# Opening of the first mixer: constant operands for the PE warm-up, a split first projection step over the z banks, and reordered startup work on ScalarE and VectorE

A Trainium2 kernel in Tile, reviewed for correctness before it was run.

## The reference

~~~python
import jax, jax.numpy as jnp
from jax import lax
import numpy as np
D_MODEL = 1024
BATCH = 1
SEQ = 512
DEPTH = 2
EPS = 1e-6
CONV_WIDTH = 3
A_HEADS = 8
A_HEAD_DIM = 64
A_WIDTH = A_HEADS * A_HEAD_DIM
POOL_WINDOWS = (2, 4, 8, 16)
B_GROUPS = len(POOL_WINDOWS)
B_GROUP_DIM = 128
B_WIDTH = B_GROUPS * B_GROUP_DIM
EVEN_IN = 3 * A_WIDTH + B_WIDTH
EVEN_MIX = A_WIDTH + B_WIDTH
CHUNK = 128
C_HEADS = 8
C_HEAD_DIM = 128
C_WIDTH = C_HEADS * C_HEAD_DIM
D_FF = 2816
N_EVEN = (DEPTH + 1) // 2
N_ODD = DEPTH // 2
kernel_name = "hybrid_conv_pool_sgu_trunk"
def rms_norm(x, g):
    x32 = x.astype(jnp.float32)
    y = x32 * lax.rsqrt(jnp.mean(x32 * x32, axis=-1, keepdims=True) + EPS)
    return y.astype(x.dtype) * g
def causal_dwconv3(x, w):
    s = x.shape[1]
    xp = jnp.pad(x, ((0, 0), (CONV_WIDTH - 1, 0), (0, 0)))
    y = xp[:, 0:s] * w[0]
    for k in range(1, CONV_WIDTH):
        y = y + xp[:, k:k + s] * w[k]
    return y
def short_gated_conv(gate_b, gate_c, val, conv_w):
    return gate_b * causal_dwconv3(gate_c * val, conv_w)
def multiscale_pool(z, w_pool, pool_scale):
    b, s, _ = z.shape
    z32 = z.astype(jnp.float32).reshape(b, s, B_GROUPS, B_GROUP_DIM)
    cs = jnp.cumsum(z32, axis=1)
    pos = jnp.arange(1, s + 1, dtype=jnp.float32)[None, :, None]
    outs = []
    for g, w in enumerate(POOL_WINDOWS):
        csg = cs[:, :, g]
        shifted = jnp.pad(csg, ((0, 0), (w, 0), (0, 0)))[:, :s]
        count = jnp.minimum(pos, jnp.float32(w))
        outs.append((csg - shifted) / count - z32[:, :, g])
    pooled = jnp.stack(outs, axis=2).astype(z.dtype)
    mixed = jnp.einsum('bsgc,gcd->bsgd', pooled, w_pool)
    return mixed.reshape(b, s, B_WIDTH) * pool_scale
def chunked_spatial_gating(u, v, sgu_norm, w_spatial, b_spatial):
    b, s, _ = u.shape
    n = s // CHUNK
    vn = rms_norm(v, sgu_norm).reshape(b, n, CHUNK, C_HEADS, C_HEAD_DIM)
    mask = jnp.tril(jnp.ones((CHUNK, CHUNK), dtype=w_spatial.dtype))
    ws = w_spatial * mask
    gate = jnp.einsum('hts,bnshc->bnthc', ws, vn) + b_spatial.T[None, None, :, :, None]
    return u * gate.reshape(b, s, C_WIDTH)
def gated_conv_ffn(x, w_gate, w_up, conv_w, conv_b, w_down):
    g = jnp.einsum('bsd,df->bsf', x, w_gate)
    g = causal_dwconv3(g, conv_w) + conv_b
    up = jnp.einsum('bsd,df->bsf', x, w_up)
    return jnp.einsum('bsf,fd->bsd', jax.nn.silu(g) * up, w_down)
def setup_inputs(seed: int = 0) -> dict:
    key = jax.random.key(seed)
    ks = jax.random.split(key, 20)
    f32 = jnp.float32
    nrm = lambda k, shape, s: jax.random.normal(k, shape, f32) * s
    return {
        "x": nrm(ks[0], (BATCH, SEQ, D_MODEL), 1.0),
        "norm_mix": 1.0 + nrm(ks[1], (DEPTH, D_MODEL), 0.05),
        "norm_ffn": 1.0 + nrm(ks[2], (DEPTH, D_MODEL), 0.05),
        "final_norm": 1.0 + nrm(ks[3], (D_MODEL,), 0.05),
        "w_in_even": nrm(ks[4], (N_EVEN, D_MODEL, EVEN_IN), D_MODEL ** -0.5),
        "conv_a": nrm(ks[5], (N_EVEN, CONV_WIDTH, A_WIDTH), CONV_WIDTH ** -0.5),
        "w_pool": nrm(ks[6], (N_EVEN, B_GROUPS, B_GROUP_DIM, B_GROUP_DIM), B_GROUP_DIM ** -0.5),
        "pool_scale": 1.0 + nrm(ks[7], (N_EVEN, B_WIDTH), 0.1),
        "w_out_even": nrm(ks[8], (N_EVEN, EVEN_MIX, D_MODEL), EVEN_MIX ** -0.5),
        "w_in_odd": nrm(ks[9], (N_ODD, D_MODEL, 2 * C_WIDTH), D_MODEL ** -0.5),
        "sgu_norm": 1.0 + nrm(ks[10], (N_ODD, C_WIDTH), 0.05),
        "w_spatial": nrm(ks[11], (N_ODD, C_HEADS, CHUNK, CHUNK), CHUNK ** -0.5),
        "b_spatial": 1.0 + nrm(ks[12], (N_ODD, C_HEADS, CHUNK), 0.05),
        "w_out_odd": nrm(ks[13], (N_ODD, C_WIDTH, D_MODEL), C_WIDTH ** -0.5),
        "w_ffn_gate": nrm(ks[14], (DEPTH, D_MODEL, D_FF), D_MODEL ** -0.5),
        "w_ffn_up": nrm(ks[15], (DEPTH, D_MODEL, D_FF), D_MODEL ** -0.5),
        "conv_ffn": nrm(ks[16], (DEPTH, CONV_WIDTH, D_FF), CONV_WIDTH ** -0.5),
        "b_conv_ffn": nrm(ks[17], (DEPTH, D_FF), 0.02),
        "w_ffn_down": nrm(ks[18], (DEPTH, D_FF, D_MODEL), D_FF ** -0.5),
    }
def reference(x, norm_mix, norm_ffn, final_norm, w_in_even, conv_a, w_pool, pool_scale,
              w_out_even, w_in_odd, sgu_norm, w_spatial, b_spatial, w_out_odd,
              w_ffn_gate, w_ffn_up, conv_ffn, b_conv_ffn, w_ffn_down):
    h = x
    for layer in range(DEPTH):
        xn = rms_norm(h, norm_mix[layer])
        if layer % 2 == 0:
            i = layer // 2
            proj = jnp.einsum('bsd,de->bse', xn, w_in_even[i])
            a_b = proj[..., 0:A_WIDTH]
            a_c = proj[..., A_WIDTH:2 * A_WIDTH]
            a_v = proj[..., 2 * A_WIDTH:3 * A_WIDTH]
            z_b = proj[..., 3 * A_WIDTH:]
            y_a = short_gated_conv(a_b, a_c, a_v, conv_a[i])
            y_b = multiscale_pool(z_b, w_pool[i], pool_scale[i])
            mix = jnp.concatenate([y_a, y_b], axis=-1)
            h = h + jnp.einsum('bse,ed->bsd', mix, w_out_even[i])
        else:
            i = layer // 2
            proj = jax.nn.gelu(jnp.einsum('bsd,de->bse', xn, w_in_odd[i]), approximate=False)
            u = proj[..., :C_WIDTH]
            v = proj[..., C_WIDTH:]
            mix = chunked_spatial_gating(u, v, sgu_norm[i], w_spatial[i], b_spatial[i])
            h = h + jnp.einsum('bse,ed->bsd', mix, w_out_odd[i])
        hn = rms_norm(h, norm_ffn[layer])
        h = h + gated_conv_ffn(hn, w_ffn_gate[layer], w_ffn_up[layer], conv_ffn[layer],
                               b_conv_ffn[layer], w_ffn_down[layer])
    return rms_norm(h, final_norm)
_drawn_inputs = setup_inputs
def setup_inputs(seed=0):
    import zlib
    import numpy as np
    out = dict(_drawn_inputs(seed))
    spreads = {}
    factors = {'sgu_norm': 4.152, 'b_spatial': 2.868, 'b_conv_ffn': 5.152}
    for name, (base, spread) in spreads.items():
        noise = np.random.default_rng([zlib.crc32(name.encode()), seed]).standard_normal(out[name].shape)
        drawn = base * np.exp(spread * noise) if base else spread * noise
        out[name] = __import__('jax').numpy.asarray(drawn.astype(out[name].dtype))
    for name, factor in factors.items():
        out[name] = (out[name] * factor).astype(out[name].dtype)
    return out
~~~

## The kernel before

This version passed the check below.

Parts that the change does not touch are left out, as marked.

~~~python
from contextlib import ExitStack
import concourse.bass as bass
import concourse.tile as tile
from concourse import mybir
from concourse._compat import with_exitstack
from concourse.masks import make_identity
F32 = mybir.dt.float32
F32R = mybir.dt.float32r
BF16 = mybir.dt.bfloat16
AF = mybir.ActivationFunctionType
ALU = mybir.AluOpType
PSUM = bass.MemoryType.PSUM
P = 128
D = 1024
S = 512
NK = D // P
NT = S // P
FF = 2816
NF = FF // P
EPS = 1e-6
WINDOWS = (2, 4, 8, 16)
PAD = 16
WARM = (8, 512)
STAY = (3, 256)
LINE = 64
@with_exitstack
def tile_trunk(ctx: ExitStack, tc: tile.TileContext, x, norm_mix, norm_ffn, final_norm,
               w_in_even, conv_a, w_pool, pool_scale, w_out_even, w_in_odd, sgu_norm,
               w_spatial, b_spatial, w_out_odd, w_ffn_gate, w_ffn_up, conv_ffn,
               b_conv_ffn, w_ffn_down, out):
# ... lines 31 to 33 left out
    cp = ctx.enter_context(tc.tile_pool(name="cp", bufs=1))
    wp = ctx.enter_context(tc.tile_pool(name="wp", bufs=1))
    tp = ctx.enter_context(tc.tile_pool(name="tp", bufs=2))
    ps_mm = ctx.enter_context(tc.tile_pool(name="ps_mm", bufs=7, space=PSUM))
    ps_aux = ctx.enter_context(tc.tile_pool(name="ps_aux", bufs=1, space=PSUM))
    def mm_bank(name):
        return ps_mm.tile([P, 512], F32, tag="mm", name=name)
    def aux_bank(name):
        return ps_aux.tile([P, 512], F32, tag="aux", name=name)
    inorder = tc.keep_in_program_order
    idle = tp.tile([P, 512], BF16, tag="rstd", name="idle")
    nc.vector.memset(idle, 0.0)
    def keep_busy(bank, n, cols):
        for i in range(n):
            inorder(nc.tensor.matmul(bank[:, :cols], idle[:, :P], idle[:, :cols], start=i == 0,
                                     stop=i == n - 1))
    keep_busy(aux_bank("clock"), *WARM)
    ident = cp.tile([P, P], F32, name="ident")
    make_identity(nc, ident)
    small = cp.tile([P, LINE], F32, name="small")
    ones = small[:, :1]
    nc.gpsimd.memset(ones, 1.0)
    def params0():
        return params("0", [
            ("ca", conv_rows(conv_a[0]), 12), ("psc", rows_of(pool_scale[0]), 4),
            ("ffn", rows_of(norm_ffn[0]), NK), ("cf", conv_rows(conv_ffn[0]), 3 * NF),
            ("bf", rows_of(b_conv_ffn[0]), NF)])
    def params1(order):
        return params("1", [
            ("mix", rows_of(norm_mix[1]), NK), ("bsp", b_spatial[0], NK),
            ("ffn", rows_of(norm_ffn[1]), NK), ("cf", conv_rows(conv_ffn[1]), 3 * NF),
            ("bf", rows_of(b_conv_ffn[1]), NF)], order)
    def behind(ins, first):
        if first is not None:
            tc.add_manual_dep(ins.ins, first.ins.name, mybir.DependencyInfo(
                mybir.DependencyClass.NoSync, mybir.DependencyReason.DATA), reason="order")
    eps = small[:, 1:2]
    nc.gpsimd.memset(eps, EPS)
    nc.scalar.activation(tp.tile([P, LINE], F32, tag="sd", bufs=1, name="sd_0")[:, :1], eps, AF.Sqrt)
    inv_pos = small[:, PAD : 2 * PAD]
    for t in range(PAD):
        nc.gpsimd.memset(inv_pos[:, t : t + 1], 1.0 / (t + 1))
    def params(layer, rows_, order=lambda ins: ins):
        return params_fetch(layer, rows_, nc.sync)(order)
    def params_fetch(layer, rows_, queue):
        rows = sum(n for _, _, n in rows_)
        pk = cp.tile([P, P], F32, tag="pk", bufs=1, name=f"pk{layer}")
        at, views = 0, {}
        for key, ap, n in rows_:
            queue.dma_start(pk[at : at + n, :], ap)
            views[key] = at
            at += n
        def turned(order=lambda ins: ins):
            ps = aux_bank(f"prm_ps{layer}")
            order(nc.tensor.transpose(ps[:, :rows], pk[:rows, :], ident[:rows, :rows]))
            sb = cp.tile([P, P], F32, tag="prm0" if layer == "0" else "prm1", name=f"prm{layer}")
            ins = nc.vector.tensor_copy(sb[:, :rows], ps[:, :rows])
            if order is inorder:
                order(ins)
            def col(key, i):
                return sb[:, views[key] + i : views[key] + i + 1]
            return col
        return turned
    def rows_of(ap):
        return ap.rearrange("(r p) -> r p", p=P)
    def conv_rows(ap):
        return ap.rearrange("w (r p) -> (w r) p", p=P)
    def fetch(src, a, b, name):
        raw = wp.tile([P, a, b], F32, tag="raw", bufs=4, name=f"raw_{name}")
# ... lines 103 to 107 left out
    def summed(raw, a, b, name, between=lambda: None, after=None):
        hi = wp.tile([P, a, b], F32R, tag="whi", bufs=6, name=f"whi_{name}")
        lo = wp.tile([P, a, b], F32R, tag="wlo", bufs=6, name=f"wlo_{name}")
        first = nc.scalar.activation(lo, raw, AF.Copy, scale=-1.0)
        behind(first, after)
        last_added[0] = nc.gpsimd.dma_start(lo, raw, accum_op=ALU.add)
# ... lines 114 to 116 left out
    def parts(raw, a, b, name, after=(None, None)):
        hi = wp.tile([P, a, b], F32R, tag="whi", bufs=6, name=f"whi_{name}")
        lo = wp.tile([P, a, b], F32R, tag="wlo", bufs=6, name=f"wlo_{name}")
        behind(nc.scalar.activation(hi, raw, AF.Copy), after[1])
        behind(nc.vector.tensor_tensor(lo, raw, hi.bitcast(F32), ALU.subtract), after[0])
        return hi, lo
    def mm3(ps, lhs, rhs, start, stop):
        nc.tensor.matmul(ps, lhs[0], rhs[0], start=start, stop=False)
        nc.tensor.matmul(ps, lhs[0], rhs[1], start=False, stop=False)
        nc.tensor.matmul(ps, lhs[1], rhs[0], start=False, stop=stop)
    def group(name, outs, ks, lhs, rhs, tail, on_done, before=None, at_end=None, begun=None):
        start, banks = begun or (0, {})
        head = max(0, len(ks) - tail)
        order = [(i, j) for i in range(start, head) for j in outs]
        order += [(i, j) for j in outs for i in range(head, len(ks))]
        at = start - 1
        for i, j in order:
            if i > at and before is not None:
                before(ks[i])
            at = max(at, i)
            if j not in banks:
                banks[j] = mm_bank(f"{name}_{j}")
            mm3(banks[j], lhs(ks[i], j), rhs(ks[i], j), i == 0, i == len(ks) - 1)
            if i == len(ks) - 1 and at_end is None:
                on_done(j, banks[j])
        if at_end is not None:
            at_end()
            for j in outs:
                on_done(j, banks[j])
    h = [cp.tile([P, S], F32, tag=f"h{k}", name=f"h{k}") for k in range(NK)]
    hg2 = [cp.tile([P, 2, S], F32R, name=f"hg{k}") for k in range(NK)]
    hg = [(t[:, 0], t[:, 1]) for t in hg2]
    def hg_k(k):
        return hg[k][0], hg[k][1]
    class Norm:
        def __init__(self, name, gain):
            self.name, self.gain, self.n = name, gain, 0
            self.ssq = tp.tile([P, S], F32, tag="ssq", bufs=1, name=f"ssq_{name}")
        def add(self, k):
            g = self.gain(k)
            nc.scalar.activation(hg[k][0], h[k], AF.Copy, scale=g)
            nc.vector.scalar_tensor_tensor(hg[k][1], h[k], g, hg[k][0].bitcast(F32),
                                           op0=ALU.mult, op1=ALU.subtract)
            self.square(k)
        def square(self, k, order=lambda ins: ins):
            if self.n == 0:
                order(nc.scalar.activation(self.ssq, h[k], AF.Square))
            else:
                sq = tp.tile([P, S], F32, tag="sq", name=f"sq_{self.name}{k}")
                order(nc.scalar.activation(sq, h[k], AF.Square))
                nc.gpsimd.tensor_tensor(self.ssq, self.ssq, sq, ALU.add)
            self.n += 1
        def rstd_spread(self, order=lambda ins: ins):
            ps = aux_bank(f"ssr_{self.name}")
            for t in range(NT):
                order(nc.tensor.transpose(ps[:, t * P : (t + 1) * P],
                                          self.cols[:, t : t + 1].to_broadcast([P, P]), ident))
            r = tp.tile([P, S], F32, tag="rstd", name=f"rstd_{self.name}")
            nc.scalar.copy(r, ps)
            return r
        def rstd_cols(self, order=lambda ins: ins):
            ps = aux_bank(f"ssc_{self.name}")
            for t in range(NT):
                order(nc.tensor.matmul(ps[:, t : t + 1], self.ssq[:, t * P : (t + 1) * P],
                                       ones, start=True, stop=True))
            self.cols = inv_sqrt_cols(ps[:, :NT], NT, f"{self.name}c")
            return self.cols
    root_ends = {}
    def work(key, n, name):
        if n == S:
            return tp.tile([P, S], F32, tag="sq", name=f"{key}_{name}")
        return tp.tile([P, LINE], F32, tag=key, bufs=1, name=f"{key}_{name}")[:, :n]
    def newton(ms, n, name, r):
        sd = work("sd", n, name)
        nc.scalar.activation(sd, ms, AF.Sqrt)
        nc.vector.reciprocal(r, sd)
        nc.vector.tensor_tensor(ms, ms, r, ALU.mult)
        nc.vector.scalar_tensor_tensor(ms, ms, -0.5, r, op0=ALU.mult, op1=ALU.mult)
    def inv_sqrt(r, ss, n, name):
        ms = work("ms", n, name)
        nc.vector.tensor_scalar(ms, ss, 1.0 / D, EPS, op0=ALU.mult, op1=ALU.add)
        newton(ms, n, name, r)
        return nc.vector.scalar_tensor_tensor(r, ms, 1.5, r, op0=ALU.add, op1=ALU.mult)
    def inv_sqrt_cols(ss, n, name):
        r = tp.tile([P, LINE], F32, tag="rc", name=f"rc_{name}")[:, :n]
        root_ends[name] = inv_sqrt(r, ss, n, name)
        return r
    def split(pool, src, name, scale=1.0, tag="a", bufs=None):
        hi = pool.tile([P, S], F32R, tag=f"{tag}hi", bufs=bufs, name=f"{name}_hi")
        lo = pool.tile([P, S], F32R, tag=f"{tag}lo", bufs=bufs, name=f"{name}_lo")
        nc.scalar.activation(hi, src, AF.Copy, scale=scale)
        if isinstance(scale, float):
            nc.vector.tensor_tensor(lo, src, hi.bitcast(F32), ALU.subtract)
        else:
            nc.vector.scalar_tensor_tensor(lo, src, scale, hi.bitcast(F32),
                                           op0=ALU.mult, op1=ALU.subtract)
        return hi, lo
# ... lines 214 to 217 left out
    NPADDED = 3
    ROW = S + PAD
    rows3 = cp.tile([P, NPADDED * ROW + PAD], F32, name="rows3")
    padded = [rows3[:, i * ROW : i * ROW + S + 2] for i in range(NPADDED)]
    for t in padded:
        nc.gpsimd.memset(t[:, 0:2], 0.0)
    turn = [0]
    def padded_tile():
        turn[0] += 1
        return padded[turn[0] % NPADDED]
    def half_weights(name, w, ks, gi):
        chunks = {}
        for i in range(0, len(ks), 2):
            k0 = min(ks[i], ks[i + 1])
            hi, lo = weights(
                w[k0 * P : (k0 + 2) * P, gi * 512 : gi * 512 + 512]
                .rearrange("(k p) c -> p k c", p=P), 2, 512, f"{name}_{gi}_{k0}")
            chunks[k0], chunks[k0 + 1] = (hi, lo, 0), (hi, lo, 1)
        return chunks
    def project(name, w, acts, ks, norm, before=None, halves=(0, 1), tail=4):
        for gi in halves:
            chunks = half_weights(name, w, ks, gi)
            def lhs(k, j):
                hi, lo, n = chunks[k]
                cs = slice(j * P, (j + 1) * P)
                return hi[:, n, cs], lo[:, n, cs]
            def done(j, ps):
                k = gi * 4 + j
                nc.vector.tensor_tensor(h[k], ps, h[k], ALU.add)
                if norm is not None:
                    norm.add(k)
            group(f"{name}{gi}", range(4), ks, lhs, lambda k, j: acts[k], tail, done,
                  before if gi == 0 else None)
    prm0 = prm1 = None
# ... lines 252 to 258 left out
    def in_group(name, w, c0, lhs_is_weight, on_done, tail, chunks=None, before=None,
                 after=(None, None), begun=None, after_later=None):
        if chunks is None:
            chunks = {}
            for k in range(0, NK, 2):
                in_parts(chunks, k, in_fetch(name, w, c0, k, 2),
                         after_later if k and after_later else after)
        def wt(k, j):
            cs = slice(j * P, (j + 1) * P)
            return chunks[k][0][:, cs], chunks[k][1][:, cs]
        def wt_wide(k, j):
            return chunks[k]
        def tokens(k, j):
            cs = slice(j * P, (j + 1) * P)
            return hg[k][0][:, cs], hg[k][1][:, cs]
        if lhs_is_weight:
            group(name, range(4), list(range(NK)), wt, lambda k, j: hg_k(k), tail, on_done, before,
                  begun=begun)
        else:
            group(name, range(4), list(range(NK)), tokens, wt_wide, tail, on_done, before)
    def mixer0():
        nonlocal prm0
        w = w_in_even[0]
        with tc.tile_pool(name="m0", bufs=1) as mp:
            first_gain = tp.tile([P, LINE], F32, tag="ms", bufs=1, name="first_gain")[:, :1]
            nc.scalar.dma_start(first_gain, norm_mix[0][:P].rearrange("(p o) -> p o", o=1))
            prm_mix = {"turned": params_fetch("mix", [("mix", rows_of(norm_mix[0]), NK)],
                                              nc.scalar)}
            norm = Norm("m0", lambda k: prm_mix["col"]("mix", k))
            zchunks = {}
            xt = {}
            def load(k, n):
                t = mp.tile([P, NT, n * P], F32, tag="four", bufs=5, name=f"xt{k}")
                nc.sync.dma_start(
                    t, x[:, k * P : (k + n) * P].rearrange("(t p) d -> p t d", p=P))
                for i in range(n):
                    xt[k + i] = t[:, :, i * P : (i + 1) * P]
                raws[k] = in_fetch("z", w, 1536, k, n)
            raws = {}
            fed = [None, None]
            def put_square(ins):
                fed[1] = inorder(ins)
            for k, n in ((0, 1), (1, 1), (2, 2), (4, 2)):
                load(k, n)
            def turn(k):
                order = inorder if k < 3 else lambda ins: ins
                split_at = HALF if k == 0 else S
                banks = [mm_bank(f"xt_ps{k}_{i}") for i in range(S // split_at)]
                def turned_(cs):
                    return banks[cs.start // split_at][:, cs.start % split_at :][:, : cs.stop - cs.start]
                for t in range(NT):
                    order(nc.tensor.transpose(turned_(slice(t * P, (t + 1) * P)), xt[k][:, t, :],
                                              ident))
                pieces = [slice(i, i + split_at) for i in range(0, S, split_at)]
                if k == 0:
                    keep_busy(mm_bank("busy"), *STAY)
                if k in raws:
                    raw, a, b, name = raws.pop(k)
                    hi = wp.tile([P, a, b], F32R, tag="whi", bufs=6, name=f"whi_{name}")
                    lo = wp.tile([P, a, b], F32R, tag="wlo", bufs=6, name=f"wlo_{name}")
                    for i in range(a):
                        zchunks[k + i] = hi[:, i, :], lo[:, i, :], raw[:, i, :]
                whi, wlo, wraw = zchunks[k]
                g = prm_mix["col"]("mix", k) if k else first_gain
                def low_weights():
                    inorder(nc.vector.tensor_tensor(wlo, wraw, whi.bitcast(F32), ALU.subtract))
                if k > 2:
                    inorder(nc.scalar.activation(whi, wraw, AF.Copy))
                for cs in pieces[-1:]:
                    inorder(nc.scalar.activation(hg[k][0][:, cs], turned_(cs), AF.Copy, scale=g))
                if k == 0:
                    for cs in (slice(0, 256), slice(256, 512)):
                        inorder(nc.vector.tensor_copy(whi[:, cs], wraw[:, cs]))
                    cs = pieces[0]
                    inorder(nc.vector.tensor_scalar_mul(hg[k][0][:, cs], turned_(cs), g))
                elif k <= 2:
                    inorder(nc.scalar.activation(whi, wraw, AF.Copy))
                else:
                    low_weights()
                if k == 0:
                    low_weights()
                for cs in pieces:
                    fed[0] = inorder(nc.vector.scalar_tensor_tensor(
                        hg[k][1][:, cs], turned_(cs), g, hg[k][0].bitcast(F32)[:, cs],
                        op0=ALU.mult, op1=ALU.subtract))
                if 0 < k <= 2:
                    low_weights()
                if k == 0:
                    prm_mix["col"] = prm_mix["turned"](inorder)
                for cs in pieces:
                    inorder(nc.vector.tensor_copy(h[k][:, cs], turned_(cs)))
                if k > 0:
                    norm.square(k - 1, put_square)
                if k == 0:
                    load(6, 2)
                elif k == NK - 1:
                    norm.square(k, put_square)
            def ahead(k):
                for at in {2: (3,), 3: (4, 5), 5: (6, 7)}.get(k, ()):
                    turn(at)
            def z_first():
                banks = {j: mm_bank(f"z_{j}") for j in range(4)}
                turn(0)
                for k in range(2):
                    for n, (l, r) in enumerate(((0, 0), (1, 0), (0, 1))):
                        for j in range(4):
                            inorder(nc.tensor.matmul(
                                banks[j], zchunks[k][l][:, j * P : (j + 1) * P], hg[k][r],
                                start=k == n == 0, stop=False))
                        if n == 0:
                            turn(k + 1)
                return banks
            W = S + PAD
            mix = {}
            pooled = {}
            rstd = [None]
            zs = {}
            def z_copy(g, ps):
                zs[g] = mp.tile([P, S + LINE], F32, tag="z", bufs=4, name=f"z{g}")[:, :W]
                nc.gpsimd.memset(zs[g][:, :PAD], 0.0)
                nc.scalar.copy(zs[g][:, PAD:], ps)
            def z_done(g, ps):
                if g == 2:
                    norm.rstd_cols()
                z_copy(g, ps)
            def pool_all(k):
                if k == 1:
                    rstd[0] = norm.rstd_spread()
                    for g in range(4):
                        z_pool(g)
            def z_pool(g):
                win, z = WINDOWS[g], zs[g]
                nc.vector.tensor_tensor(z[:, PAD:], z[:, PAD:], rstd[0], ALU.mult)
                s, step = z, 1
                while step < win:
                    s2 = mp.tile([P, S + LINE], F32, tag="zs", bufs=2, name=f"zs{g}_{step}")[:, :W]
# ... lines 395 to 398 left out
                pl = mp.tile([P, S], F32, tag="pl", bufs=2, name=f"pl{g}")
# ... lines 400 to 403 left out
                nc.vector.tensor_tensor(pl[:, :e], pl[:, :e], z[:, PAD : PAD + e], ALU.subtract)
                pooled[g] = split(mp, pl, f"pl{g}", tag="mix", bufs=8)
            in_group("z", w, 1536, True, z_done, 2, zchunks, ahead, begun=(2, z_first()))
            prm0 = params0()
            wpl = mp.tile([P, 4, P], F32, name="wpl")
            nc.sync.dma_start(wpl, w_pool[0].rearrange("g c d -> c g d"))
            wpl_hi = mp.tile([P, 4, P], F32R, name="wpl_hi")
            wpl_lo = mp.tile([P, 4, P], F32R, name="wpl_lo")
            behind(nc.scalar.activation(wpl_hi, wpl, AF.Copy), fed[1])
            behind(nc.vector.tensor_tensor(wpl_lo, wpl, wpl_hi.bitcast(F32), ALU.subtract), fed[0])
            ac = {}
            def c_done(j, ps):
                if j % 2 == 0:
                    ac["pair"] = mp.tile([P, 2, S], F32, tag="four", bufs=5, name=f"ac{j}")
                t = ac["pair"][:, j % 2, :]
                nc.vector.tensor_tensor(t, ps, rstd[0], ALU.mult)
                nc.gpsimd.tensor_tensor(t, t, rstd[0], ALU.mult)
                ac[j] = t
            in_group("ac", w, 512, True, c_done, 4, after=fed, before=pool_all,
                     after_later=(root_ends["m0c"], fed[1]))
            cv = {}
            def v_done(j, ps):
                p = padded_tile()
                nc.vector.tensor_tensor(p[:, 2:], ps, ac[j], ALU.mult)
                if j % 2 == 0:
                    cv["pair"] = mp.tile([P, 2, S], F32, tag="four", bufs=5, name=f"cv{j}")
                    ya.append(cv["pair"])
                t = cv["pair"][:, j % 2, :]
                conv3(t, p, *(prm0("ca", 4 * i + j) for i in range(3)))
                nc.gpsimd.tensor_tensor(t, t, rstd[0], ALU.mult)
                cv[j] = t
            yb, ya = [], []
            in_group("av", w, 1024, True, v_done, 4)
            for g in range(4):
                ps = mm_bank(f"pm{g}")
                mm3(ps, (wpl_hi[:, g, :], wpl_lo[:, g, :]), pooled[g], True, True)
                mix[4 + g] = split(mp, ps, f"yb{g}", scale=prm0("psc", g), tag="mix", bufs=8)
                if g % 2 == 0:
                    yb.append(mp.tile([P, 2, S], F32, tag="four", bufs=5, name=f"ybr{g}"))
                nc.scalar.activation(yb[-1][:, g % 2, :], ps, AF.Copy, scale=prm0("psc", g))
            def b_done(j, ps):
                nc.vector.tensor_tensor(cv[j], ps, cv[j], ALU.mult)
                mix[j] = split(mp, cv[j], f"ya{j}", tag="mix", bufs=8)
            in_group("ab", w, 0, True, b_done, 4)
            nxt = Norm("f0", lambda k: prm0("ffn", k))
            t43 = {}
            def sums_of(k):
                if k not in (1, 2):
                    return
                q = k - 1
                block_sums_of(ya[q], yb[q])
                for n in range(2):
                    kp = 2 * q + n
                    nc.scalar.activation(hg[4 + kp][0], ya[q][:, n, :], AF.Copy)
                    nc.vector.tensor_tensor(hg[4 + kp][1], ya[q][:, n, :],
                                            hg[4 + kp][0].bitcast(F32), ALU.subtract)
                for i in range(2):
                    for n in range(2):
                        at = 4 * q + 2 * i + n
                        tag, bufs = ("z", 4) if at < 4 else ("zs", 2) if at < 6 else ("pl", 2)
                        t = mp.tile([P, 2, HALF], F32R, tag=tag, bufs=bufs, name=f"t43_{at}")
                        src = yb[q][:, n, i * HALF : (i + 1) * HALF]
                        nc.scalar.activation(t[:, 1], src, AF.Copy, scale=-1.0)
                        nc.gpsimd.dma_start(t[:, 1], src, accum_op=ALU.add)
                        nc.scalar.activation(t[:, 0], src, AF.Copy)
                        t43[i, 2 * q + n] = t[:, 0], t[:, 1]
            project("oe", w_out_even[0], mix, [4, 5, 6, 7, 0, 1, 2, 3], nxt, before=sums_of,
                    halves=(0,))
            project_blocks("oe1", w_out_even[0], mix,
                           {6: lambda kp: tuple(x[:, :HALF] for x in hg[4 + kp]),
                            5: lambda kp: tuple(x[:, HALF:] for x in hg[4 + kp]),
                            4: lambda kp: t43[0, kp], 7: lambda kp: t43[1, kp]}, nxt,
                           mp.tile([P, 4, HALF], F32, tag="four", bufs=5, name="oe_s1"))
            return nxt
    def block_sums_of(y0, y1):
# ... lines 479 to 482 left out
        nc.vector.tensor_tensor(t4, t4, t2, ALU.subtract)
    def project_blocks(name, w, acts, sums, norm, spare):
        raw = {}
        for i, j in ((0, 0), (1, 0), (1, 1), (0, 1)):
# ... lines 487 to 507 left out
        def moving(product, kp):
            if product in (1, 2, 3):
                c = slice(HALF, S) if product == 3 else slice(0, HALF)
                return tuple(x[:, c] for x in acts[kp + (0 if product == 1 else NP)])
            return sums[product](kp)
# ... lines 513 to 515 left out
        for product in (1, 2, 5, 6, 3, 7, 4):
            for i in range(2):
                hi, lo = stat[product]
                c = slice(i * P, (i + 1) * P)
                if product == 3:
                    banks[i].pop("e")
                ps = multiply(banks[i], f"{name}_{product}{i}", product,
                              lambda kp: (hi[:, kp, c], lo[:, kp, c]),
# ... lines 524 to 529 left out
    STEPS = [(0, None, True), (2, (0, 2, 0), False), (4, (0, 2, 1), True)]
    for f in range(6, NF, 4):
        STEPS += [(f, (f - 4, f, 0), False), (f + 2, (f - 4, f, 1), f + 4 < NF)]
    HALF = S // 2
    NP = NK // 2
    PAIRS = [k for i in range(NP) for k in (i, i + NP)]
    FIRST_BY_DMA = 4
    FIRST_WIDE = ({"g": 6, "u": 8}, {"g": 4, "u": 6})
    BANK = {1: "a", 6: "a", 7: "a", 4: "a", 5: "e", 3: "e", 2: "b"}
    last_matmul = [None]
    def multiply(banks, name, product, left, right, both=None, lows=()):
# ... lines 541 to 560 left out
        return ps
    def ffn_weights(layer, f, order):
        cs = slice(f * P, (f + 2) * P)
        return {(key, half): fetch(
# ... lines 565 to 567 left out
    class Ffn:
        def __init__(self, layer, prm, norm, ap, sums):
            self.layer, self.prm, self.ap, self.acts = layer, prm, ap, {}
            self.norm, self.sums = norm, sums
# ... lines 572 to 576 left out
        def conv(self, t, ft):
            ap, prm, n = self.ap, self.prm, f"{self.layer}_{ft}"
            c = ap.tile([P, S], F32, tag="c", bufs=2, name=f"c{n}")
# ... lines 580 to 584 left out
        def silu(self, c, ft):
            name = f"s{self.layer}_{ft}"
            s = (self.ap.tile([P, S], F32, tag="s", bufs=3, name=name) if ft % 2 else
                 tp.tile([P, S], F32, tag="sq", name=name))
# ... lines 589 to 592 left out
        def pair_weights(self, order):
            ch = {}
            for key, half in order:
                name = f"{key}{self.layer}_0_{half}"
                raw = wp.tile([P, 4, 2 * P], F32, tag="raw", bufs=4, name=f"raw_{name}")
# ... lines 598 to 630 left out
        def block_sums(self, kp):
            n, g1, h1 = f"{self.layer}_{kp}", self.prm("ffn", kp + NP), h[kp + NP]
            t = self.ap.tile([P, 4, HALF], F32, tag="sum", bufs=3, name=f"t{n}")
# ... lines 634 to 645 left out
            t41 = self.ap.tile([P, 2, 2, HALF], F32R, name=f"t41_{n}")
# ... lines 647 to 676 left out
        def unit(self, name):
            return [wp.tile([P, 2, 4, P], F32R, tag=f"w{x}", bufs=6, name=f"w{x}_{name}")
                    for x in ("hi", "lo")]
        def halves(self, hi, lo, src):
            nc.scalar.activation(hi, src, AF.Copy)
            nc.vector.tensor_tensor(lo, src, hi.bitcast(F32), ALU.subtract)
        def prepare(self, f):
# ... lines 684 to 692 left out
            for key in "gu":
                r0, r1 = raws[key, 0][0], raws[key, 1][0]
                s12 = ap.tile([P, 2, 4, P], F32, tag="sum", bufs=3, name=f"s12{key}_{n}")
                s34 = s12 if key == "u" else ap.tile([P, 2, 4, P], F32, tag="sum", bufs=3,
# ... lines 697 to 727 left out
        def products(self, f, stat):
            layer, ap, n = self.layer, self.ap, f"{self.layer}_{f}"
            banks = {"g": {}, "u": {}}
            kept = ap.tile([P, 3, HALF], F32, tag="kept", bufs=1, name=f"kept{n}")
# ... lines 732 to 738 left out
            def in_both(key, product):
                first = FIRST_WIDE[layer]
                return f >= first[key] or f == first["g"] and product in (2, 5, 3)
            def add(d, bank, halves):
                ins = None
                for half in halves:
                    ins = nc.vector.tensor_tensor(d, bank[:, half * HALF : (half + 1) * HALF], d,
                                                  ALU.add)
                return ins
            def after(key, product, bank):
                halves = range(1 + in_both(key, product))
                if product in onto:
# ... lines 751 to 823 left out
    def ffn0(norm):
        nonlocal prm1
        with tc.tile_pool(name="f0", bufs=1) as ap:
            def sums(kp):
                return [ap.tile([P, 2, HALF], F32R, name=f"t{i}_{kp}") for i in (2, 3)]
# ... lines 829 to 837 left out
    def mixer1(norm):
        w = w_in_odd[0]
        with tc.tile_pool(name="m1", bufs=1) as mp:
            g_bc = mp.tile([P, 1, D], F32, name="g_bc")
            nc.scalar.dma_start(g_bc, sgu_norm.rearrange("(o l) d -> o l d", o=1)
                                .to_broadcast([P, 1, D]))
            def v_group(half, hooks):
                chunks = {}
                c0 = 1024 + half * 512
                for kp in range(NP):
                    raw = wp.tile([P, 2, 512], F32, tag="raw", bufs=4, name=f"raw_v{half}_{kp}")
# ... lines 849 to 865 left out
            ssv = mp.tile([P, 4, PAD], F32, name="ssv")[:, :, :NT]
            def v_square(half, t):
                sq = tp.tile([P, S], F32, tag="sq", name=f"sqv{half}_{t}")
                nc.scalar.activation(sq, v[t][:, half * 512 : (half + 1) * 512], AF.Square,
                                     accum_out=ssv[:, half, t : t + 1])
            across = {at: mp.tile([P, 4, 512], F32, tag="vn", bufs=4, name=f"raw_vu_{at[0]}{at[1]}")
                      for at in ((0, 1), (1, 1))}
            sums = [[mp.tile([P, 2, 4, HALF], F32R, name=f"s{q}_{n}", **where)
                     for n, where in enumerate(at)]
                    for q, at in enumerate(((dict(tag="vn", bufs=4),) * 2,
                                            (dict(tag="u", bufs=2), dict(tag="ws", bufs=1))))]
            def halves(dst, src):
                nc.scalar.activation(dst[0], src, AF.Copy)
                nc.vector.tensor_tensor(dst[1], src, dst[0].bitcast(F32), ALU.subtract)
            def block_sums(kp):
                t = mp.tile([P, 4, HALF], F32, tag="v", bufs=4, name=f"nx{kp}")
# ... lines 882 to 892 left out
            SUM = {5: 0, 6: 1, 7: 2, 3: 3}
# ... lines 894 to 976 left out
            v = [mp.tile([P, D], F32, tag="v", bufs=4, name=f"v{t}") for t in range(NT)]
# ... lines 978 to 981 left out
            def v_normed(half):
                hi = mp.tile([P, NT, S], F32R, tag="vn", bufs=4, name=f"vnh{half}")
                lo = mp.tile([P, NT, S], F32R, tag="vn", bufs=4, name=f"vnl{half}")
# ... lines 985 to 994 left out
            def spatial(j):
# ... lines 996 to 999 left out
                if j % 2 == 0:
                    gt["pair"] = mp.tile([P, 2, S], F32, tag="v", bufs=4, name=f"gt{j}")
# ... lines 1002 to 1010 left out
            def turned(j):
                half, i = j // 4, j % 4
                if i == 0:
                    mix["t", half] = [mp.tile([P, 4, S], F32R, tag="vn", bufs=4,
# ... lines 1015 to 1022 left out
                if i % 2 == 0:
                    whole[half].append(mp.tile([P, 2, S], F32, tag="v", bufs=4, name=f"mr{j}"))
                nc.scalar.copy(whole[half][-1][:, i % 2, :], ps)
            u[0] = mp.tile([P, NT, S], F32, tag="u", bufs=2, name="u0")
# ... lines 1027 to 1035 left out
            ws = wp.tile([P, NK, P], F32, tag="raw", bufs=4, name="ws")
# ... lines 1037 to 1039 left out
            wsT = mp.tile([P, 2, NK, P], F32R, tag="ws", bufs=1, name="wsT")
# ... lines 1041 to 1064 left out
            u[1] = mp.tile([P, NT, S], F32, tag="u", bufs=2, name="u1")
# ... lines 1066 to 1075 left out
            def sums_of(q):
# ... lines 1077 to 1082 left out
                t = mp.tile([P, 2, 2, S], F32R, tag="u", bufs=2, name=f"t43_{q}")
# ... lines 1084 to 1091 left out
            project_blocks("oo1", w_out_odd[0], mix,
# ... lines 1093 to 1096 left out
                           mp.tile([P, 4, HALF], F32, tag="ws", bufs=1, name="oo_s1"))
            return nxt
    def ffn1(norm):
        with tc.tile_pool(name="f1", bufs=1) as ap:
            def sums(kp):
                return [cp.tile([P, 2, HALF], F32R, tag=f"h{k}", name=f"t23_{k}")
# ... lines 1103 to 1105 left out
            y = [ap.tile([P, D], F32, name=f"y{t}") for t in range(NT)]
            ssf = ap.tile([P, NT, PAD], F32, name="ssf")
# ... lines 1108 to 1123 left out
            def half_down(a, b, half):
                ks, cs = list(range(a, b)), slice(half * 512, half * 512 + 512)
                chunks = half_weights(f"dn{a}", w_ffn_down[1], ks, half)
                def lhs(k, t):
                    ts_ = slice(t * P, (t + 1) * P)
                    return acts[k][0][:, ts_], acts[k][1][:, ts_]
# ... lines 1130 to 1140 left out
            fin = ap.tile([P, D], F32, tag="sum", bufs=3, name="fin")
# ... lines 1142 to 1144 left out
            t1, t2 = (ap.tile([P, 2, S], F32, tag="sum", bufs=3, name=f"dnt{i}") for i in (1, 2))
# ... lines 1146 to 1160 left out
            blocks = {}
            def block(product, n, srcs, keep=lambda ins: ins):
                hi, lo = (x.rearrange("p (a b) -> p a b", a=2) for x in hg[n])
                blocks[product], last = (hi, lo), None
# ... lines 1165 to 1174 left out
                return last
            def minus(dst, x, y_, keep=lambda ins: ins):
                for n in range(2):
                    keep(nc.vector.tensor_tensor(dst[n], x[n], y_[n], ALU.subtract))
            a11, a12 = ([rows[a + 2 * i + n][:, :HALF] for n in range(2)] for i in range(2))
            a21, a22 = ([rows[a + 2 * i + n][:, HALF:] for n in range(2)] for i in range(2))
            s1, s2 = (ap.tile([P, 2, HALF], F32, tag="c", bufs=2, name=f"dns{i}") for i in (1, 2))
# ... lines 1182 to 1187 left out
            banks = {}
            def product(p, i, c0=0, c1=512, bank=None):
                at = bank or BANK[p], i
                first = at not in banks
# ... lines 1192 to 1204 left out
            rows_f = [wp.tile([P, D], F32, tag="raw", bufs=4, name=f"yf{t}") for t in range(NT)]
            factor, root = ([ssf[:, t, i : i + 1] for t in range(NT)] for i in (4, 5))
            def taken(p, i, cs, bank=None):
                t = i + 2 * (p in (5, 7, 4))
                part = cs if bank else slice(0, 512)
                return inorder(add(y[t][:, cs], product(p, i, part.start, part.stop, bank), t))
            def squared(t, cs, engine=act):
                sq = tp.tile([P, S], F32, tag="sq", name=f"sqf{t}_{cs.start}")
# ... lines 1213 to 1228 left out
            def times(engine, t, cs):
                inorder(engine.tensor_tensor(rows_f[t][:, cs], y[t][:, cs], fin[:, cs], ALU.mult))
            def scaled(engine, t, cs, queue=nc.sync):
                dst, src, r = y[t][:, cs], rows_f[t][:, cs], factor[t]
                inorder(act.activation(dst, src, AF.Copy, scale=r) if engine is act else
# ... lines 1234 to 1313 left out
_INS = ["x", "norm_mix", "norm_ffn", "final_norm", "w_in_even", "conv_a", "w_pool", "pool_scale",
        "w_out_even", "w_in_odd", "sgu_norm", "w_spatial", "b_spatial", "w_out_odd", "w_ffn_gate",
        "w_ffn_up", "conv_ffn", "b_conv_ffn", "w_ffn_down"]
_OUTS = [((1, 512, 1024), "float32")]
def kernel(**inputs):
# ... lines 1319 to 1325 left out
    for name in _INS:
        a = _np.ascontiguousarray(inputs[name])
        arrays[f"in_{name}_dram"] = a
        args.append(nc.dram_tensor(f"in_{name}_dram", a.shape, _mybir.dt.from_np(a.dtype),
                                   kind="ExternalInput").ap())
    for i, (shape, dtype) in enumerate(_OUTS):
        dt = _mybir.dt.from_np(_np.dtype(dtype))
        args.append(nc.dram_tensor(f"out_{i}_dram", shape, dt, kind="ExternalOutput").ap())
# ... lines 1334 to 1338 left out
~~~

## The change

The change shortens the start of the kernel. The warm-up matmuls read a built-in bf16 constant, so they no longer wait for a memset. The first chunk of tokens and weights is handled by its own `turn_first`, which shares the rounding between ScalarE and VectorE and issues the first product of the z projection in two 256-column halves, each as soon as its half of `hg[0][0]` exists. The parameter fetch and the Sqrt table warm-up move into a fixed order at the head of the ScalarE queue, and one fewer filler matmul runs.

~~~diff
--- before.py
+++ after.py
@@ -20,9 +20,9 @@
 EPS = 1e-6
 WINDOWS = (2, 4, 8, 16)
 PAD = 16
 WARM = (8, 512)
-STAY = (3, 256)
+STAY = (2, 256)
 LINE = 64
 @with_exitstack
 def tile_trunk(ctx: ExitStack, tc: tile.TileContext, x, norm_mix, norm_ffn, final_norm,
                w_in_even, conv_a, w_pool, pool_scale, w_out_even, w_in_odd, sgu_norm,
@@ -40,13 +40,12 @@
         return ps_mm.tile([P, 512], F32, tag="mm", name=name)
     def aux_bank(name):
         return ps_aux.tile([P, 512], F32, tag="aux", name=name)
     inorder = tc.keep_in_program_order
-    idle = tp.tile([P, 512], BF16, tag="rstd", name="idle")
-    nc.vector.memset(idle, 0.0)
     def keep_busy(bank, n, cols):
         for i in range(n):
-            inorder(nc.tensor.matmul(bank[:, :cols], idle[:, :P], idle[:, :cols], start=i == 0,
+            inorder(nc.tensor.matmul(bank[:, :cols], nc.const_aps.tensor(1.0, [P, P], BF16),
+                                     nc.const_aps.tensor(1.0, [P, cols], BF16), start=i == 0,
                                      stop=i == n - 1))
     keep_busy(aux_bank("clock"), *WARM)
     ident = cp.tile([P, P], F32, name="ident")
     make_identity(nc, ident)
@@ -68,20 +67,19 @@
             tc.add_manual_dep(ins.ins, first.ins.name, mybir.DependencyInfo(
                 mybir.DependencyClass.NoSync, mybir.DependencyReason.DATA), reason="order")
     eps = small[:, 1:2]
     nc.gpsimd.memset(eps, EPS)
-    nc.scalar.activation(tp.tile([P, LINE], F32, tag="sd", bufs=1, name="sd_0")[:, :1], eps, AF.Sqrt)
     inv_pos = small[:, PAD : 2 * PAD]
     for t in range(PAD):
         nc.gpsimd.memset(inv_pos[:, t : t + 1], 1.0 / (t + 1))
     def params(layer, rows_, order=lambda ins: ins):
         return params_fetch(layer, rows_, nc.sync)(order)
-    def params_fetch(layer, rows_, queue):
+    def params_fetch(layer, rows_, queue, first=lambda ins: ins):
         rows = sum(n for _, _, n in rows_)
         pk = cp.tile([P, P], F32, tag="pk", bufs=1, name=f"pk{layer}")
         at, views = 0, {}
         for key, ap, n in rows_:
-            queue.dma_start(pk[at : at + n, :], ap)
+            first(queue.dma_start(pk[at : at + n, :], ap))
             views[key] = at
             at += n
         def turned(order=lambda ins: ins):
             ps = aux_bank(f"prm_ps{layer}")
@@ -119,12 +117,12 @@
         lo = wp.tile([P, a, b], F32R, tag="wlo", bufs=6, name=f"wlo_{name}")
         behind(nc.scalar.activation(hi, raw, AF.Copy), after[1])
         behind(nc.vector.tensor_tensor(lo, raw, hi.bitcast(F32), ALU.subtract), after[0])
         return hi, lo
-    def mm3(ps, lhs, rhs, start, stop):
-        nc.tensor.matmul(ps, lhs[0], rhs[0], start=start, stop=False)
-        nc.tensor.matmul(ps, lhs[0], rhs[1], start=False, stop=False)
-        nc.tensor.matmul(ps, lhs[1], rhs[0], start=False, stop=stop)
+    def mm3(ps, lhs, rhs, start, stop, skip=False):
+        nc.tensor.matmul(ps, lhs[0], rhs[0], start=start, stop=False, skip_group_check=skip)
+        nc.tensor.matmul(ps, lhs[0], rhs[1], start=False, stop=False, skip_group_check=skip)
+        nc.tensor.matmul(ps, lhs[1], rhs[0], start=False, stop=stop, skip_group_check=skip)
     def group(name, outs, ks, lhs, rhs, tail, on_done, before=None, at_end=None, begun=None):
         start, banks = begun or (0, {})
         head = max(0, len(ks) - tail)
         order = [(i, j) for i in range(start, head) for j in outs]
@@ -135,9 +133,9 @@
                 before(ks[i])
             at = max(at, i)
             if j not in banks:
                 banks[j] = mm_bank(f"{name}_{j}")
-            mm3(banks[j], lhs(ks[i], j), rhs(ks[i], j), i == 0, i == len(ks) - 1)
+            mm3(banks[j], lhs(ks[i], j), rhs(ks[i], j), i == 0, i == len(ks) - 1, begun is not None)
             if i == len(ks) - 1 and at_end is None:
                 on_done(j, banks[j])
         if at_end is not None:
             at_end()
@@ -282,9 +280,10 @@
         with tc.tile_pool(name="m0", bufs=1) as mp:
             first_gain = tp.tile([P, LINE], F32, tag="ms", bufs=1, name="first_gain")[:, :1]
             nc.scalar.dma_start(first_gain, norm_mix[0][:P].rearrange("(p o) -> p o", o=1))
             prm_mix = {"turned": params_fetch("mix", [("mix", rows_of(norm_mix[0]), NK)],
-                                              nc.scalar)}
+                                              nc.scalar, inorder)}
+            inorder(nc.scalar.activation(work("sd", 1, "0"), eps, AF.Sqrt))
             norm = Norm("m0", lambda k: prm_mix["col"]("mix", k))
             zchunks = {}
             xt = {}
             def load(k, n):
@@ -299,73 +298,83 @@
             def put_square(ins):
                 fed[1] = inorder(ins)
             for k, n in ((0, 1), (1, 1), (2, 2), (4, 2)):
                 load(k, n)
+            def chunk(k):
+                raw, a, b, name = raws.pop(k)
+                hi = wp.tile([P, a, b], F32R, tag="whi", bufs=6, name=f"whi_{name}")
+                lo = wp.tile([P, a, b], F32R, tag="wlo", bufs=6, name=f"wlo_{name}")
+                for i in range(a):
+                    zchunks[k + i] = hi[:, i, :], lo[:, i, :], raw[:, i, :]
+            def low_part(k, ps, g, cs=slice(0, S)):
+                return inorder(nc.vector.scalar_tensor_tensor(
+                    hg[k][1][:, cs], ps, g, hg[k][0].bitcast(F32)[:, cs],
+                    op0=ALU.mult, op1=ALU.subtract))
+            def turn_first(banks):
+                chunk(0)
+                whi, wlo, wraw = zchunks[0]
+                halves = [slice(0, HALF), slice(HALF, S)]
+                turned_ = [mm_bank(f"xt_ps0_{i}")[:, :HALF] for i in range(2)]
+                for t in range(NT):
+                    inorder(nc.tensor.transpose(turned_[t // 2][:, t % 2 * P : (t % 2 + 1) * P],
+                                                xt[0][:, t, :], ident))
+                inorder(nc.vector.tensor_scalar_mul(hg[0][0][:, halves[0]], turned_[0], first_gain))
+                keep_busy(mm_bank("busy"), *STAY)
+                inorder(nc.scalar.activation(whi[:, halves[0]], wraw[:, halves[0]], AF.Copy))
+                inorder(nc.vector.tensor_copy(whi[:, halves[1]], wraw[:, halves[1]]))
+                inorder(nc.scalar.activation(hg[0][0][:, halves[1]], turned_[1], AF.Copy,
+                                             scale=first_gain))
+                prm_mix["col"] = prm_mix["turned"](inorder)
+                for i in range(2):
+                    for j in range(4):
+                        inorder(nc.tensor.matmul(
+                            banks[j][:, halves[i]], whi[:, j * P : (j + 1) * P],
+                            hg[0][0][:, halves[i]], start=i == 0, stop=False,
+                            skip_group_check=True))
+                inorder(nc.vector.tensor_tensor(wlo, wraw, whi.bitcast(F32), ALU.subtract))
+                for i in range(2):
+                    low_part(0, turned_[i], first_gain, halves[i])
+                for i in range(2):
+                    inorder(nc.vector.tensor_copy(h[0][:, halves[i]], turned_[i]))
+                load(6, 2)
             def turn(k):
                 order = inorder if k < 3 else lambda ins: ins
-                split_at = HALF if k == 0 else S
-                banks = [mm_bank(f"xt_ps{k}_{i}") for i in range(S // split_at)]
-                def turned_(cs):
-                    return banks[cs.start // split_at][:, cs.start % split_at :][:, : cs.stop - cs.start]
+                ps = mm_bank(f"xt_ps{k}")
                 for t in range(NT):
-                    order(nc.tensor.transpose(turned_(slice(t * P, (t + 1) * P)), xt[k][:, t, :],
-                                              ident))
-                pieces = [slice(i, i + split_at) for i in range(0, S, split_at)]
-                if k == 0:
-                    keep_busy(mm_bank("busy"), *STAY)
+                    order(nc.tensor.transpose(ps[:, t * P : (t + 1) * P], xt[k][:, t, :], ident))
                 if k in raws:
-                    raw, a, b, name = raws.pop(k)
-                    hi = wp.tile([P, a, b], F32R, tag="whi", bufs=6, name=f"whi_{name}")
-                    lo = wp.tile([P, a, b], F32R, tag="wlo", bufs=6, name=f"wlo_{name}")
-                    for i in range(a):
-                        zchunks[k + i] = hi[:, i, :], lo[:, i, :], raw[:, i, :]
+                    chunk(k)
                 whi, wlo, wraw = zchunks[k]
-                g = prm_mix["col"]("mix", k) if k else first_gain
+                g = prm_mix["col"]("mix", k)
                 def low_weights():
                     inorder(nc.vector.tensor_tensor(wlo, wraw, whi.bitcast(F32), ALU.subtract))
                 if k > 2:
                     inorder(nc.scalar.activation(whi, wraw, AF.Copy))
-                for cs in pieces[-1:]:
-                    inorder(nc.scalar.activation(hg[k][0][:, cs], turned_(cs), AF.Copy, scale=g))
-                if k == 0:
-                    for cs in (slice(0, 256), slice(256, 512)):
-                        inorder(nc.vector.tensor_copy(whi[:, cs], wraw[:, cs]))
-                    cs = pieces[0]
-                    inorder(nc.vector.tensor_scalar_mul(hg[k][0][:, cs], turned_(cs), g))
-                elif k <= 2:
+                inorder(nc.scalar.activation(hg[k][0], ps, AF.Copy, scale=g))
+                if k <= 2:
                     inorder(nc.scalar.activation(whi, wraw, AF.Copy))
                 else:
                     low_weights()
-                if k == 0:
+                fed[0] = low_part(k, ps, g)
+                if k <= 2:
                     low_weights()
-                for cs in pieces:
-                    fed[0] = inorder(nc.vector.scalar_tensor_tensor(
-                        hg[k][1][:, cs], turned_(cs), g, hg[k][0].bitcast(F32)[:, cs],
-                        op0=ALU.mult, op1=ALU.subtract))
-                if 0 < k <= 2:
-                    low_weights()
-                if k == 0:
-                    prm_mix["col"] = prm_mix["turned"](inorder)
-                for cs in pieces:
-                    inorder(nc.vector.tensor_copy(h[k][:, cs], turned_(cs)))
-                if k > 0:
-                    norm.square(k - 1, put_square)
-                if k == 0:
-                    load(6, 2)
-                elif k == NK - 1:
+                inorder(nc.vector.tensor_copy(h[k], ps))
+                norm.square(k - 1, put_square)
+                if k == NK - 1:
                     norm.square(k, put_square)
             def ahead(k):
                 for at in {2: (3,), 3: (4, 5), 5: (6, 7)}.get(k, ()):
                     turn(at)
             def z_first():
                 banks = {j: mm_bank(f"z_{j}") for j in range(4)}
-                turn(0)
+                turn_first(banks)
                 for k in range(2):
                     for n, (l, r) in enumerate(((0, 0), (1, 0), (0, 1))):
-                        for j in range(4):
-                            inorder(nc.tensor.matmul(
-                                banks[j], zchunks[k][l][:, j * P : (j + 1) * P], hg[k][r],
-                                start=k == n == 0, stop=False))
+                        if n or k:
+                            for j in range(4):
+                                inorder(nc.tensor.matmul(
+                                    banks[j], zchunks[k][l][:, j * P : (j + 1) * P], hg[k][r],
+                                    start=False, stop=False, skip_group_check=True))
                         if n == 0:
                             turn(k + 1)
                 return banks
             W = S + PAD
~~~

## The check

The check is the build for the chip, then a run in the instruction-level simulator with its race detector on. The run must end, and the outputs must be finite and agree with the reference within bounds. The ways it can end:

A. it passes
B. a data race: two accesses to the same memory (SBUF, PSUM or DRAM) that nothing orders, a PSUM bank conflict among them
C. a semaphore race: a wait that different increments can meet, or an increment or clear that is not ordered with a wait and can change what the wait sees
D. deadlock or hang: instructions wait on each other for ever, whether the build finds the cycle, the simulator stops, or the run times out
E. NaN or inf turns up in an output or on the way
F. wrong values: finite, but they differ from the reference by more than the check allows
G. a read of memory that was never written or still holds another tile's data, or an access out of bounds
H. the build refuses the kernel: no space, an operand or instruction that the hardware rules do not allow, or a check of the builder such as low-precision accumulation
I. the chip stops the program with an error

## The review, before the run

**Accumulation in the z banks (least trusted place).** `turn_first` writes `banks[j][:, halves[i]]` with `start=i == 0`, so columns 256–511 of each z bank never get a start of their own.
- The Trainium skill's PSUM page says a first matmul clears the written-bits of the whole 2 KiB bank over the quadrants it writes. All 128 rows are written, so all four quadrants are cleared.
- The i=0 matmul therefore sets bits on columns 0–255 and leaves 256–511 clear. The i=1 matmul then overwrites there, so neither NaN fill nor old data is added.
- The loop runs i outside j under `inorder`, so half 0 of a bank always precedes half 1. Swapped, the start would clear the bits of half 1, and the next product would overwrite it.
- Every later matmul on these banks has `start=False`: products 1 and 2 of k=0, all of k=1, and `group` from `start=2`, where `i == 0` is false.
- `if n or k` skips exactly the product already issued. No product is lost or doubled.
- Two open column ranges in one bank could upset the group check. `skip_group_check=True` is on every z matmul, and `group` passes it through `begun is not None`. Other `mm3` callers keep the default.

**PSUM slots.** `ps_mm` has 7 buffers. First writes run `xt_ps0_0`, `xt_ps0_1`, `busy`, `z_0`..`z_3`, which makes 7, then `xt_ps1`. `busy` has no reader, so its slot frees after its own two matmuls. `xt_ps2` can take the slot of `xt_ps0_0` after the `h[0]` copies, which need nothing later from PE. The order of first writes matches the old one. The aux bank passes from `clock` to the parameter transpose as before.

**Ordering cycles.**
- PE runs transposes, filler, parameter transpose, z halves, then `turn(1)`.
- VectorE runs the hi half, the weight half, the parameter copy, `wlo`, the low parts, then the `h[0]` copies.
- ScalarE runs the parameter DMA, Sqrt, weight half, hi half.
- The parameter copy waits on the PE transpose, which waits on the DMA at the head of the ScalarE chain. No edge points backward, so there is no cycle.

**Races and bank conflicts.**
- `turned_[0]` is read only by VectorE.
- `turned_[1]` is read by ScalarE, then by VectorE's `low_part`. That instruction also reads the half of `hg[0][0]` that ScalarE writes, so it is ordered after it.
- `whi` is written half by ScalarE and half by VectorE. The matmuls and the `wlo` subtraction are ordered by tracked dependencies.
- In `turn(k)`, `low_part` depends on ScalarE's write of `hg[k][0]`, so the two engines do not read that bank together.

**SBUF reuse.** The raws are 0, 1, 2, 4 and 6 over four `raw` buffers. `load(6, 2)` still follows every reader of raw 0. The `four` tag uses five of five buffers. `whi` and `wlo` use five of six. `first_gain` holds the `ms` slot until the k=0 low parts, well before the root needs it. `sd_0` frees after its own activation.

**Constants.** `nc.const_aps.tensor(1.0, ..., BF16)` depends on that value and dtype being registered, which no line here shows. Its result is never read, so only the build could object. Zero-step operands are legal for PE where, as here, the step is an input's only free dim. The `rstd` tag keeps its size without `idle`.

**Indices and names.** `chunk(0)` pops raw 0, and `turn(k)` calls `chunk` only for keys still in `raws`. `prm_mix["col"]` is set before `turn(1)` uses it. `work` and `HALF` are defined before `mixer0` runs. `norm.square(k - 1)` starts at k=1, after `h[0]` is written.

**Numerics.** The same three hi/lo products per chunk are summed. Only the engine that rounds some halves differs, and each low part is computed against the actual high part.

Chances: A 88%, B 2%, C 1%, D 2%, E 1%, F 2%, G 1%, H 3%, I 0%.

Forecast: A

## The result

The version passed the check. It also gave the right result on a Trainium2 chip.

## Why

**One start per z bank, with columns 256–511 never started.** `turn_first` issues `banks[j][:, halves[i]]` with `start=i == 0`, and i is the outer loop. The Trainium skill's PSUM page says a starting matmul clears the written-bits of the whole bank over the quadrants it writes, then overwrites its own output. Each z matmul writes all 128 rows, so all four quadrants are cleared. Columns 256–511 are left with clear bits, and the i=1 matmul overwrites there.

From then on every z matmul into these banks adds. The rest of `z_first` passes `start=False`. `group` begins at chunk 2 because `begun` is `(2, z_first())`, so its `i == 0` is false.

What small changes here would do to the sums (none of them run):
- With `start=True` on both halves, the second start clears the bits of columns 0–255. The next full-width product then overwrites the first product there.
- With j outside i, each bank still gets half 0 first, so the result would hold. With the halves reversed and the start left on half 0, half 1 loses its first product in the same way.
- Without `if n or k`, the hi·hi product of chunk 0 is added twice.

**The order among those matmuls.** The z matmuls of `z_first` and `turn_first` are all wrapped in `inorder`, so the starting matmul of a bank cannot be moved behind a later one. The full-width products also write columns that overlap both halves of the same tile, which the scheduler tracks.

**Slots in `ps_mm`.** With `bufs=7`, the first writes are `xt_ps0_0`, `xt_ps0_1`, `busy` and `z_0` to `z_3`, which is seven. `xt_ps1` is the eighth and takes the slot of `busy`, which has no reader and ends with its second matmul. `xt_ps2` needs a bank of the first transpose. The last readers of those banks are the two copies into `h[0]` on VectorE, and they wait on nothing PE issues after `xt_ps2`. A reader of `busy` placed behind `turn(1)` would have kept that slot taken, and `xt_ps1` would have had to wait for a bank of the first transpose instead (not run).

**Fixed order across engines.** PE holds the parameter transpose before the first z matmul, and VectorE holds the parameter copy before `wlo`. The transpose needs the parameter DMA, which now heads the fixed ScalarE order ahead of the Sqrt. The input of that Sqrt is `eps`, which GpSimd writes. Placing the parameter turn ahead of the first z products requires that none of its inputs depends on them, and none does.

**Two engines on one bank.** `turned_[0]` is read by VectorE alone. `turned_[1]` is read by ScalarE and then by `low_part`, which also reads the `hg[0][0]` half that ScalarE writes. The copy into `h[0]` follows on VectorE in fixed order. The data dependence therefore separates the two engines.

**Numerics.** Each `low_part` subtracts the high part actually written, whichever engine rounded it. The three products per chunk are the same as before.

**Not settled.** The pass shows that `nc.const_aps.tensor(1.0, ..., BF16)` builds and is readable at the warm-up. No line shows where that constant is written or what orders it before the first matmul. What `skip_group_check` suppresses is inferred from its name, and a build without it was not run. Whether the change is faster is not shown.

## On a chip

A simulator pass leaves open whether its written-bits match the silicon for the unstarted half of each z bank, since the Trainium skill's PSUM page says a kernel inherits whatever bits and data the last one left. The page describes the clear as covering the whole bank, and the reported right result on a Trainium2 chip agrees with it. That run does not show timing or every prior state of PSUM.

## The review in hindsight

The deciding step was the first one: "The i=0 matmul therefore sets bits on columns 0–255 and leaves 256–511 clear. The i=1 matmul then overwrites there". It combined the bank-wide clear, the outer loop over i and the later `start=False` flags, and it closed the place most likely to give wrong sums. The count of seven first writes, with `busy` freed before `xt_ps1`, closed the slot question.

One step was too strong. On the constant operand the review said "Its result is never read, so only the build could object." A constant that was never written, or written without order, could also have been refused as an unwritten read or reported as a race, whatever becomes of the result. What orders its writing was not examined, and no line shown settles it; the pass shows that the check found no fault there.

"Zero-step operands are legal for PE" was stated bare. The code gave better support: `rstd_spread` already feeds `self.cols[:, t : t + 1].to_broadcast([P, P])` to a PE transpose.

## What to carry to other kernels

When a matmul that later matmuls still add to is split by columns within one PSUM bank, give the start flag only to the first piece issued in that bank, fix the order, and check that this piece writes every quadrant the others write and that every later matmul of the same accumulation has the flag off. When a product is moved earlier, confirm that the old loop skips exactly that product. When work is moved within fixed engine orders, count first writes against slots and check that each early instruction waits on nothing issued behind it. A filler matmul's operand still needs a written and ordered source, even if its result is never read.
